# A change to a kernel

A Trainium2 kernel in raw Bass. Each change is traced through the code before it is run; then its result is given, and at the end why.

## The inputs

From the reference program:

~~~python
D_MODEL = 1024
BATCH = 1
SEQ = 128
DEPTH = 2
DEC_BATCH = 1
DEC_SEQ = 512
PAST_LEN = 128
GRID_W = 64
CHUNK = 128
N_EVEN = (DEPTH + 1) // 2
N_ODD = DEPTH // 2
N_SUB = 3
D_FF = 2816
EPS = 1e-6
ROPE_THETA = 10000.0
A_GROUPS = 4
A_DIM = 128
A_WIDTH = A_GROUPS * A_DIM
B_HEADS = 8
B_KV = 2
HEAD_DIM = 64
B_WIDTH = B_HEADS * HEAD_DIM
IN_EVEN = 2 * A_WIDTH + B_WIDTH + 2 * B_KV * HEAD_DIM
MIX_EVEN = A_WIDTH + B_WIDTH
EVEN_SPLITS = (A_WIDTH, 2 * A_WIDTH, 2 * A_WIDTH + B_WIDTH, 2 * A_WIDTH + B_WIDTH + B_KV * HEAD_DIM)
C_HEADS = 4
C_DK = 128
C_DV = 128
C_WIDTH = C_HEADS * C_DV
N_DIR = 2
N_GATES = N_DIR * 2 * C_HEADS
D_GROUPS = 4
D_DIM = 128
D_WIDTH = D_GROUPS * D_DIM
IN_ODD = 2 * C_HEADS * C_DK + 2 * C_WIDTH + N_GATES + D_WIDTH
MIX_ODD = C_WIDTH + D_WIDTH
ODD_SPLITS = (C_HEADS * C_DK, 2 * C_HEADS * C_DK, 2 * C_HEADS * C_DK + C_WIDTH,
              2 * C_HEADS * C_DK + 2 * C_WIDTH, 2 * C_HEADS * C_DK + 2 * C_WIDTH + N_GATES)
~~~

The reference program's inputs, by name, type and shape:

~~~text
x_prompt: float32 [1, 128, 1024]
x_sample: float32 [1, 512, 1024]
c: float32 [1, 1024]
cache_k: float32 [1, 1, 128, 2, 64]
cache_v: float32 [1, 1, 128, 2, 64]
state_C: float32 [1, 1, 2, 4, 128, 128]
state_n: float32 [1, 1, 2, 4, 128]
state_m: float32 [1, 1, 2, 4]
c_ctx: float32 [1024]
norm_gain: float32 [2, 3, 1024]
w_mod: float32 [2, 1024, 9216]
b_mod: float32 [2, 9216]
ffn_w_in: float32 [2, 2, 1024, 5632]
ffn_w_out: float32 [2, 2, 2816, 1024]
w_in_even: float32 [1, 1024, 1792]
w_out_even: float32 [1, 1024, 1024]
spatial_w: float32 [1, 4, 128, 128]
spatial_b: float32 [1, 4, 128]
sgu_gain: float32 [1, 4, 128]
q_gain: float32 [1, 64]
k_gain: float32 [1, 64]
w_in_odd: float32 [1, 1024, 2576]
b_gate_odd: float32 [1, 2, 2, 4]
w_out_odd: float32 [1, 1024, 1024]
~~~

## The kernel

This version passes the check below. Parts that the changes do not touch are left out, as marked.

~~~python
import concourse.bass as bass
from concourse import mybir
from contextlib import ExitStack
import numpy as np
F32 = mybir.dt.float32
F32R = mybir.dt.float32r
ALU = mybir.AluOpType
ACT = mybir.ActivationFunctionType
AX = mybir.AxisListType
P = 128
D = 1024
KT = D // P
# ... lines 13 to 17 left out
DEPTH = 2
# ... lines 19 to 43 left out
QUAD = 4
# ... lines 45 to 49 left out
MC = DEPTH * N_MOD // P
# ... lines 51 to 55 left out
def trunk(nc, a, out):
    with ExitStack() as ctx:
        sems = {}
        def sem(name):
            sems[name] = ctx.enter_context(nc.semaphore(name))
            return sems[name]
# ... lines 62 to 122 left out
        first_turn = place("first_turn", [P, MOD_TILES, MOD_ROWS], at=WORK + 5120)
        bank2 = [ctx.enter_context(nc.psum_tensor(f"banks{2 * i}_{2 * i + 1}", [P, 2, 512], F32)) for i in range(4)]
        bank = [bank2[i // 2][:, i % 2, :] for i in range(8)]
        MODB = 4
        FIRST_SUM_BANK = (4, 1, 1, 1)
        X_BY_ACT = (0, 2)
        ROWS_AFTER = 6
        HEAD_LEAD = GRAIN_BUFS - 1
        SUM_LESS = ((0, 0), (0, 1), (1, 0))
        SUM_BANK = (6, 7)
        token_sums = [bank[b][:, HALF:HALF + len(SUM_TILES)] for b in SUM_BANK]
        inverse_of = [bank[b][:, 0:HALF] for b in SUM_BANK]
# ... lines 135 to 143 left out
        mod_first_in = [sem(f"mod_first_in{r}") for r in range(QUAD)]
# ... lines 145 to 158 left out
        p5_kept = sem("p5_kept")
        u2_kept = sem("u2_kept")
        c11_done = sem("c11_done")
        c12_done = sem("c12_done")
        c22_done = sem("c22_done")
        z_ready = sem("z_ready")
        sums_of_forms_ready = sem("sums_of_forms_ready")
        form12_hi = sem("form12_hi")
        form12_lo = sem("form12_lo")
        first_sum = sem("first_sum")
        first_silu = sem("first_silu")
        first_prod = sem("first_prod")
# ... lines 171 to 188 left out
        scaled_ready = sem("scaled_ready")
# ... lines 190 to 197 left out
        HD, NH, NKV = HEAD_DIM, B_HEADS, B_KV
# ... lines 199 to 250 left out
        OUT_SPLITS = {6: 9, 14: 10}
        FIRST_WHOLE = 6
# ... lines 253 to 384 left out
        h_done = sem("h_done")
        st_taken = sem("st_taken")
        gate_dve_abs = sem("gate_dve_abs")
        h_final = sem("h_final")
# ... lines 389 to 391 left out
        GROUPS = [(0, 0), (0, 1)]
        for i in range(TT - 1):
            GROUPS += [(1 + i, 0), (TT - 1 - i, 1)]
        NG = len(GROUPS)
        SEEN = [sum(g[0] == t for g in GROUPS[:n]) for n, (t, _) in enumerate(GROUPS)]
# ... lines 397 to 403 stand in the diff
        SAME_TILE = [n > 0 and GROUPS[n][0] == GROUPS[n - 1][0] for n in range(NG)]
        def tiles_until(n):
            return sum(not same for same in SAME_TILE[:n + 1])
        def nd_view(n):
            return bank2[1 if n == NG - 1 else 2][:, :, :].rearrange("p b (j c) -> p b j c", j=2)
        def nd_of(n, h):
            return bank[(2 if n == NG - 1 else 4) + h // 2][:, h % 2 * 2 * P:h % 2 * 2 * P + P + 1]
# ... lines 411 to 522 left out
        BY_PRODUCTS = [kind for kind in range(FIRST_KIND, DEPTH * 3 * N_SUB) if kind not in BY_ADDING]
# ... lines 524 to 533 left out
        for kind in range(FIRST_KIND, DEPTH * 3 * N_SUB):
# ... lines 535 to 580 left out
        def first_rows(n, kt):
            if n < QUAD - 1:
# ... lines 583 to 586 left out
        def scaled_done(n, kt, hf):
            if n == 0:
                return 4 * (kt // 2) + 2 * hf + kt % 2 + 1
            return 2 * KT * n + KT * hf + kt + 1
# ... lines 591 to 599 left out
        def z_part(f, kts, hf):
            z11, z21, z12_, z22_ = quadrants(f)
            tile = ((z11, z12_), (z21, z22_))[kts.start // HK][hf]
            return tile[:, kts.start % HK:kts.start % HK + kts.stop - kts.start, :]
# ... lines 604 to 644 left out
        MIX_NORMS = (1, 4)
        def mod_col(v, layer, kind, kt):
            return mod[:, v, bass.ds((layer * 3 * N_SUB + kind) * KT + kt, 1)]
# ... lines 648 to 656 left out
        def _(sp):
# ... lines 658 to 688 left out
            def rows_free(f):
                sp.wait_ge(scaled_ready, 2 * KT * (norm_at[f] + 1))
                if f == 0:
                    sp.wait_ge(first_kept, QUAD)
# ... lines 693 to 702 left out
            def ffn(f):
                for d in range(DOUBLES):
                    last, c = last_of_chunk(d), chunk_of(d)
                    for where in windows_of(f, d)[1:]:
                        load_window(f, where)
                    added = ADDED[f].get(c) if last else None
# ... lines 709 to 713 left out
                    if last:
# ... lines 715 to 719 left out
                    if last:
# ... lines 721 to 725 left out
                    if last and d + 1 < DOUBLES:
# ... lines 727 to 730 left out
                    if last and d + 1 < DOUBLES:
# ... lines 732 to 831 left out
            def load_first(n):
                if n == QUAD - 1:
                    sp.wait_ge(mod_first_sum, 1)
                for j in range(2):
                    c0 = j * D + n * (MOD_COLS // 2)
                    src, cols = w_mod[0][:, :, c0:c0 + MOD_COLS // 2], slice(j * MOD_COLS // 2, (j + 1) * MOD_COLS // 2)
                    if n < QUAD - 1:
# ... lines 839 to 869 left out
        def _(pe):
            def split_product(outs, w3, v3, first, last, onto_read=False):
                for i, (w, v) in enumerate(((0, 0), (0, 1), (1, 0))):
                    for o, cols in outs:
                        ins = pe.matmul(o, w3[w], v3[v][cols], start=first and i == 0, stop=last and i == 2,
                                        skip_group_check=onto_read)
                return ins
            def free_parts(f, d, t):
# ... lines 878 to 883 left out
                elif t == 1:
# ... lines 885 to 888 left out
                elif t == 2:
                    pe.wait_ge(prod_done, 22 * f + 2 * d)
                elif t == 3:
                    pe.wait_ge(p5_kept, done + 2)
                elif t == 4:
                    pe.wait_ge(p1_kept, done + 2)
            def free_part(f, d, t, s):
# ... lines 896 to 898 left out
                elif t == 5:
                    pe.wait_ge(u2_kept, n)
                elif t == 6:
# ... lines 902 to 909 left out
            def plain_part(f, hf, k, g, s):
# ... lines 911 to 913 left out
                if s == 0:
                    if k >= HK:
                        pe.wait_ge(form_lo[2 + hf], HK * f + k % HK + 1)
                    elif hf == 0:
# ... lines 918 to 927 left out
                elif k == KT - 1:
# ... lines 929 to 941 left out
            def opening_double(next_sums):
                for n in range(QUAD):
# ... lines 944 to 947 left out
                    if n + 1 < QUAD:
# ... lines 949 to 952 left out
                pe.wait_ge(first_kept, QUAD)
# ... lines 954 to 995 left out
            def mod_products(f, half):
                for kind, kt in grains_of(half):
# ... lines 998 to 1001 left out
                    for b in range(QUAD):
# ... lines 1003 to 1005 left out
            def mix_products(m, grains):
                pe.wait_ge(mix_mod_in, 16 * KT * (m + 1))
                for kt in grains:
                    for b in range(QUAD):
# ... lines 1010 to 1014 left out
            def acc_sums(f, kind):
                pe.wait_ge(mod_added, adds_before(kind) + 2 * KT)
                bank_free(f, kind)
                for v in range(2):
                    for b in range(QUAD):
# ... lines 1020 to 1141 left out
            def wide_part(unit, group, t, second):
# ... lines 1143 to 1152 left out
                elif second:
# ... lines 1154 to 1163 left out
            def fresh_token_units():
                pe.wait_ge(lo_ready, EU + 1)
                for kt in range(KT):
                    if kt == 2:
                        half_sums(1, 1)
                    elif kt == HK - 1:
# ... lines 1170 to 1199 left out
            def even_pe():
# ... lines 1201 to 1205 left out
                for t in range(TT):
                    if t == 0:
                        pe.wait_ge(tok_kept_dve, TT)
                    elif t == 2:
                        pe.wait_ge(kind_kept, MIX_KINDS[0] - FIRST_KIND + 1)
                    elif t >= 3:
# ... lines 1212 to 1228 left out
                for m, (u, i) in enumerate(((5, 0), (5, 1), (6, 0), (7, 0))):
                    if m == 0:
                        pe.wait_ge(tok_kept_dve, 2 * TT)
                    elif m == 1:
# ... lines 1233 to 1247 left out
                for n in range(3):
                    if n == 0:
                        pe.wait_ge(spatial_gated, 3)
                    elif n == 2:
# ... lines 1252 to 1258 left out
                def scores(u):
# ... lines 1260 to 1268 left out
                    elif u == 2:
                        pe.wait_ge(turn_kept_dve, 4)
                        pe.wait_ge(turn_kept_act, 4)
                    elif u == HK:
# ... lines 1273 to 1337 left out
                for u in range(PAIRS + 2):
# ... lines 1339 to 1344 left out
                    if u in EARLY_PIECES and u < FIRST_WHOLE:
# ... lines 1346 to 1348 left out
                    if u in EARLY_PIECES and u >= FIRST_WHOLE:
# ... lines 1350 to 1361 left out
            def odd_pe():
                def fresh_pairs(unit):
# ... lines 1364 to 1370 left out
                    for hf in range(2):
                        if hf == 0:
                            pe.wait_ge(lo_ready, unit + 1)
                        for kt in range(KT):
                            if hf == 0:
                                if kt == 2:
                                    half_sums(4, 1)
                                elif kt == HK - 1:
# ... lines 1379 to 1425 left out
                for t in range(TT):
                    if t == 0:
                        pe.wait_ge(gate_dve, 1)
                    elif t == 3:
                        pe.wait_ge(gate_dve, 3)
                    elif t == 4:
# ... lines 1432 to 1473 left out
                def token_transform(g):
                    def turned_by(t, s, rows, table, first, last):
                        return pe.matmul(quarter_bank(g)[:, rows, :], uv[:, t, g, s * P:(s + 1) * P], table,
                                         start=first, stop=last)
# ... lines 1478 to 1490 left out
                def bcast(n):
# ... lines 1492 to 1494 left out
                    elif n == 1:
                        pe.wait_ge(k_kept_dve, 2)
                    elif n == 2:
# ... lines 1498 to 1518 left out
                def numerators(n):
# ... lines 1520 to 1524 left out
                    elif n < NG - 1:
                        pe.wait_ge(h_done, n)
                    if n >= 4:
                        pe.wait_ge(st_taken, n - 1)
                    elif given:
# ... lines 1530 to 1556 left out
                            ins = pe.matmul(bank[7][:, h:h + 1], k_h, v_w[:, c, h, P:P + 1], start=True, stop=True)
                    ins.then_inc(st_ready, 1)
                def turn_hidden(i):
                    t, n = H_TURNS[i]
# ... lines 1561 to 1568 stand in the diff
                pe.wait_ge(uv_kept_act, TT)
                pe.wait_ge(uv_kept_dve, TT)
                pe.wait_ge(tile_kept_act, 8)
                token_transform(0)
# ... lines 1573 to 1582 left out
                for n in range(NG):
                    if n + 1 < NG:
                        keys_queries(n + 1)
                    numerators(n)
                    if n + SETS < NG:
# ... lines 1588 to 1591 left out
                def last_turns():
                    for i in range(2, TT):
                        turn_hidden(i)
                    pe.wait_ge(h_done, NG)
# ... lines 1596 to 1605 left out
            for n in range(2 * TT):
# ... lines 1607 to 1613 left out
                elif n >= 4:
# ... lines 1615 to 1628 left out
            def first_sums_of(n):
                sums = bank[FIRST_SUM_BANK[n]][:, 0:MOD_TILES * MOD_ROWS]
                pe.wait_ge(mod_first_in[n], 16 * 2 if n < QUAD - 1 else 16 * 4)
                if n > 0:
                    pe.wait_ge(first_kept, n)
                for kt in range(KT):
                    cols = first_rows(n, kt).rearrange("p (m b c) -> p b m c", b=QUAD, c=MOD_ROWS)
                    for b in range(QUAD):
# ... lines 1637 to 1652 left out
        def _(act):
# ... lines 1654 to 1660 left out
            def item_hi(f, d, t):
                if d == 0:
                    act.wait_ge(raw_in[t // 2], RAW_COUNT["in", f, d, t // 2])
                elif t in (0, 2):
                    act.wait_ge(raw_in[t // 2], RAW_COUNT["in", f, d, t // 2])
                elif t < 6:
# ... lines 1667 to 1693 left out
            def shift_tile(n, view, kt, hf):
                l, j = divmod(n, N_SUB)
                act.wait_ge(scaled_ready, scaled_done(n, kt, hf))
                v, cols = HALF_PIECES[hf][-1]
                act.activation(view[:, cols], view[:, cols], ACT.Identity, scale=mod_col(v, l, 3 * j + 1, kt),
                               bias=mod_col(v, l, 3 * j, kt)).then_inc(z_ready, 1)
            def shifted_whole(n, kt, hf):
                act.wait_ge(z_ready, scaled_done(n, kt, hf))
                if hf == 0:
                    act.wait_ge(prompt_shifted, KT * n + kt + 1)
            def shift_half(n, view, kt, hf):
                shift_tile(n, view, kt, hf)
                shifted_whole(n, kt, hf)
            def tail_squares(n, x_before, between, after_first):
                sqrt_table()
# ... lines 1709 to 1716 left out
            def mix_norm(n, unit, x_before):
# ... lines 1718 to 1720 left out
                def rounded(kt, hf):
                    shifted_whole(n, kt, hf)
# ... lines 1723 to 1744 left out
                    rounded(kt, 1)
            def form_high(n, f, kt, hf):
                kts = slice(kt, kt + 1)
# ... lines 1748 to 1754 stand in the diff
                    act.activation(b_hi[:, 0, kts, :], view, ACT.Copy).then_inc(form_hi[0], 1)
                else:
                    act.activation(b_hi[:, 5, kts, :], view, ACT.Copy).then_inc(form12_hi, 1)
# ... lines 1758 to 1802 left out
            def opening_norm():
                for n in range(QUAD):
# ... lines 1805 to 1834 left out
                part_done(f, d, 4, s)
                act.wait_ge(hid_lo_done, n - 1)
                act.activation(work[:, s, 1, :], role(d, s, "A"), ACT.Copy).then_inc(u2_kept, 1)
            def double(f, d):
# ... lines 1839 to 1844 stand in the diff
                    for s in range(2):
                        keep_p5(f, d, s)
                item_hi(f, d, 4)
                if d not in (2, 3):
# ... lines 1849 to 1854 left out
                if not last and d > 2:
# ... lines 1856 to 1860 left out
                if last and not late_weights:
                    out_hi(f, c, 0)
                elif d > 2 and not last:
# ... lines 1864 to 1871 left out
                if last:
# ... lines 1873 to 1875 left out
                for s in range(2):
                    keep_hidden(f, d, s)
                    if s == (1 if d <= 2 else 0) and not last:
                        item_hi(f, d + 1, 3)
                if last:
# ... lines 1881 to 1887 left out
            def ffn(f, after):
                for d in range(1, DOUBLES):
# ... lines 1890 to 1893 left out
                    for u in range(KT):
# ... lines 1895 to 1898 left out
                        elif d + 1 < DOUBLES:
                            item_hi(f, d + 1, u - HK)
                        elif after[1] == "mix":
                            if u == 5:
                                split_hi(FFN_AT[f] + FFN_ITEMS, "mix")
                        elif after[1] == "in" and u == HK:
# ... lines 1905 to 1911 left out
                elif after[1] == "in":
# ... lines 1913 to 1922 left out
            def even_act():
# ... lines 1924 to 1934 left out
                def split(i):
                    split_hi(EU + i, "mix" if i not in (6, 7) else "one")
                n_qk = TT * (NH + NKV)
                for i in (2, 3, 4):
                    split(i)
                roots(1, slice(0, n_qk), 1.0 / HD)
                split(5)
# ... lines 1942 to 1944 left out
                for t in range(TT):
# ... lines 1946 to 1949 left out
                    if t == 1:
                        split(6)
# ... lines 1952 to 1960 left out
                split(7)
# ... lines 1962 to 1969 left out
                split(8)
# ... lines 1971 to 1997 left out
                for u in range(PAIRS + 2):
                    if u in OUT_SPLITS and u != FIRST_WHOLE:
                        split(OUT_SPLITS[u])
                    if 1 <= u <= PAIRS:
                        keep_turned(2 * u - 2)
                    if u < PAIRS:
                        exps(2 * u)
# ... lines 2005 to 2013 stand in the diff
                        keep_values((u - 2) // (NH // 2))
                base = out_base(1) - KT
                for i, d in enumerate(LATE):
                    if i == 1:
                        split(11)
# ... lines 2019 to 2023 left out
            def odd_act():
# ... lines 2025 to 2030 left out
                def split(i):
                    split_hi(OU + i, "mix")
# ... lines 2033 to 2036 left out
                split(2)
# ... lines 2038 to 2043 left out
                split(3)
# ... lines 2045 to 2048 left out
                for i in range(4, 10):
                    split(i)
                keep(12)
                keep(13)
                split(10)
# ... lines 2054 to 2067 left out
                split(11)
# ... lines 2069 to 2086 left out
                def values(n):
                    if n in STATE_GROUPS:
                        t, d = GROUPS[n]
                        c = n % SETS
                        last = P - 1 if d == 0 else 0
                        act.wait_ge(intra_done, n + 1)
                        for h in range(CH):
                            ins = act.activation(v_w[:, c, h, :], v_one[:, t, h, :], ACT.Copy,
                                                 scale=w_intra[:, c, h, last:last + 1])
# ... lines 2096 to 2110 left out
                for n in range(SETS, NG):
# ... lines 2112 to 2114 left out
                act.wait_ge(h_final, TT)
# ... lines 2116 to 2119 left out
            for l in range(DEPTH):
# ... lines 2121 to 2165 left out
        def _(pool):
            for n in range(1, DEPTH * N_SUB):
                l, j = divmod(n, N_SUB)
                for kt in range(KT):
                    view = scaled(slice(kt, kt + 1), 0) if n in MIX_NORMS else z_part(norm_at.index(n), slice(kt, kt + 1), 0)
                    pool.wait_ge(scaled_ready, scaled_done(n, kt, 0))
                    cols = view[:, 0, 0:T_CTX]
                    pool.tensor_scalar(cols, cols, mod_col(0, l, 3 * j + 1, kt), mod_col(0, l, 3 * j, kt), ALU.mult, ALU.add)\
                        .then_inc(prompt_shifted, 1)
        @block.vector
        def _(dve):
# ... lines 2177 to 2181 left out
            def split_lo_part(unit, part):
                dve.wait_ge(hi_ready, unit + 1)
                ks = slice(part * KT, (part + 1) * KT)
                low, raw, high = (view[:, ks] for view in (split_view(w_lo, "mix", parity(unit)), raw_view("mix", parity(unit)),
# ... lines 2186 to 2189 left out
            def item_lo(f, d, t):
                dve.wait_ge(hi_ready, in_ev(f, d, t) + 1)
                q = in_slot(d, t)
                dve.tensor_tensor(ring_in(w_lo, q), operand(d, t), ring_in(w_hi, q).bitcast(F32), ALU.subtract).then_inc(lo_ready, 1)
# ... lines 2194 to 2198 left out
            def weight_sum(f, d, i):
# ... lines 2200 to 2207 left out
                out_, in0, in1, op = ((a21, a21, a22, ALU.add), (a11, a21, a11, ALU.subtract), (a12, a12, a11, ALU.subtract),
                                      (a12, a22, a11, ALU.subtract))[i]
                dve.tensor_tensor(out_, in0, in1, op).then_inc(sums_done, 1)
            def add_pieces(layer, j, d, banks, hfs):
                for hf, v, cols, in_bank in PIECES:
                    if hf in hfs:
                        xs = x[:, d, cols]
                        ins = dve.scalar_tensor_tensor(out=xs, in0=bank[banks[hf]][:, in_bank],
                                                       scalar=mod_col(v, layer, 3 * j + 2, d), in1=xs,
                                                       op0=ALU.mult, op1=ALU.add)
# ... lines 2218 to 2225 left out
            def add_sq_half(n, d, hf):
                dve.wait_ge(squared, kept_squares(n, d, hf))
                dve.wait_ge(square_added, kept_squares(n, d, hf) - 1)
                dve.tensor_tensor(ss[:, half_of(hf)], ss[:, half_of(hf)], squares[:, d % 2, half_of(hf)], ALU.add).then_inc(square_added, 1)
            def keep_kind(kind):
# ... lines 2231 to 2234 left out
                for half in range(2):
# ... lines 2236 to 2239 left out
                    chain.inc(dve.tensor_tensor(mod_tmp[:, :, :], mod_turn[:, :, 0:2].rearrange("p m v -> p v m"),
                                                mod_add[:, cols].unsqueeze(1).to_broadcast([P, 2, KT // 2]), ALU.add))
                    chain.wait()
                    chain.inc(dve.tensor_tensor(mod[:, :, cols], mod_tmp[:, :, :],
                                                mod_mul[:, cols].unsqueeze(1).to_broadcast([P, 2, KT // 2]), ALU.mult))
                    chain.wait()
                dve.sem_inc(kind_kept, 1)
            def add_grains(kind, first, n):
                for i in range(first, first + n):
# ... lines 2249 to 2257 left out
                    if kt == 0:
                        ins = dve.tensor_scalar(acc, grain[q], c_of, None, ALU.mult)
                    else:
                        dve.wait_ge(mod_added, count - 1)
                        ins = dve.scalar_tensor_tensor(out=acc, in0=grain[q], scalar=c_of, in1=acc, op0=ALU.mult, op1=ALU.add)
# ... lines 2263 to 2266 left out
            def scale_half(n, view, kts, hf):
# ... lines 2268 to 2272 left out
                dve.tensor_tensor(view, x[:, kts, half_of(hf)],
                                  inverse.unsqueeze(1).to_broadcast([P, kts.stop - kts.start, HALF]), ALU.mult).then_inc(scaled_ready, kts.stop - kts.start)
            def shift_prompt(n, view, kts):
                l, j = divmod(n, N_SUB)
                for i, kt in enumerate(range(kts.start, kts.stop)):
                    dve.wait_ge(scaled_ready, scaled_done(n, kt, 0))
                    cols = view[:, i, 0:T_CTX]
                    dve.tensor_scalar(cols, cols, mod_col(0, l, 3 * j + 1, kt), mod_col(0, l, 3 * j, kt), ALU.mult, ALU.add)\
# ... lines 2281 to 2323 left out
            def scale_form(n, f, kts, hf):
                scale_half(n, z_part(f, kts, hf), kts, hf)
            def low_form(f, kts, hf):
                ks = slice(kts.start % HK, kts.start % HK + kts.stop - kts.start)
                view = z_part(f, kts, hf)
                if kts.start < HK and hf == 1:
                    dve.wait_ge(form12_hi, HK * f + ks.stop)
                    dve.tensor_tensor(b_lo[:, 1, ks, :], view, b_hi[:, 5, ks, :].bitcast(F32), ALU.subtract)\
                        .then_inc(form12_lo, ks.stop - ks.start)
                else:
                    t = 0 if kts.start < HK else 2 + hf
                    dve.wait_ge(form_hi[t], HK * f + ks.stop)
                    dve.tensor_tensor(b_lo[:, t, ks, :], view, b_hi[:, t, ks, :].bitcast(F32), ALU.subtract)\
# ... lines 2337 to 2343 left out
            def sum_forms(n, f):
# ... lines 2345 to 2347 left out
                def gated(s, hf):
                    value = bank[PLAIN_BANKS[hf][1][s]][:, 0:HALF]
                    ins = dve.tensor_tensor(work[:, s, hf, :], work[:, s, hf, :], value, ALU.mult)
# ... lines 2351 to 2359 left out
                if f == 0:
                    item_lo(f, 1, 0)
# ... lines 2362 to 2364 left out
                if f > 0:
                    item_lo(f, 1, 0)
                item_lo(f, 1, 1)
# ... lines 2368 to 2376 left out
                item_lo(f, 1, 2)
# ... lines 2378 to 2382 left out
                item_lo(f, 1, 3)
                weight_sum(f, 1, 3)
            def norm_by_half(n, f, last_half, middle):
# ... lines 2386 to 2392 left out
                item_lo(f, 0, 2)
                low(slice(4, 5), 0)
                item_lo(f, 0, 3)
# ... lines 2396 to 2399 left out
                    scale(slice(kt, kt + 2), 1)
                    low(slice(kt - 2, kt), 1)
                low(slice(6, 8), 1)
                sum_forms(n, f)
# ... lines 2404 to 2414 stand in the diff
                        shift_first(kt)
# ... lines 2416 to 2430 stand in the diff
                k, n = 2 * d - sum(CHUNKS[:chunk_of(d)]), 22 * f + 2 * d
                dve.wait_ge(prod_done, n + s + 1)
                dve.wait_ge(hid_hi_done, n + s + 1)
                dve.tensor_tensor(hid_lo[:, k + s, :], work[:, s, 0:2, :].rearrange("p a b -> p (a b)"),
# ... lines 2435 to 2440 left out
            def add_p2(f, d, s):
                part_done(f, d, 2, s)
                dve.wait_ge(p1_kept, pairs_before(f, d) + s + 1)
                dve.tensor_tensor(work[:, s, 0, :], work[:, s, 0, :], role(d, s, "B"), ALU.add).then_inc(c11_done, 1)
            def clear_ss():
                chain.inc(dve.memset(ss[:, :], 0.0))
            def add_sq(n, d, c):
# ... lines 2448 to 2453 left out
                dve.tensor_tensor(ss[:, :], ss[:, :], squares[:, c, :], ALU.add).then_inc(square_added, 1)
            def double(f, d):
                last = last_of_chunk(d)
                c = chunk_of(d)
                n = 22 * f + 2 * d
# ... lines 2459 to 2464 stand in the diff
                item_lo(f, d, 5)
                if d == 1:
                    form_low(f, 6, quadrants(f)[1][:, :, :])
                for s in range(2):
                    add_p2(f, d, s)
                item_lo(f, d, 6)
                if not last and d > 2:
                    item_lo(f, d + 1, 0)
                for s in range(2):
                    dve.wait_ge(u2_kept, done + s + 1)
                    dve.tensor_tensor(work[:, s, 1, :], work[:, s, 1, :], role(d, s, "C"), ALU.add).then_inc(c12_done, 1)
                if d <= 2:
# ... lines 2477 to 2489 stand in the diff
                            weight_sum(f, d + 1, 1)
                if late_weights:
                    out_lo(f, c, 0)
# ... lines 2493 to 2499 stand in the diff
                    item_lo(f, d + 1, 2)
                    if d > 2:
                        weight_sum(f, d + 1, 2)
                for s in range(2):
                    dve.wait_ge(silu_done, n + s + 1)
                    part_done(f, d, 6, s)
                    dve.tensor_tensor(work[:, s, 0, :], work[:, s, 0, :], role(d, s, "A"), ALU.mult)
                    dve.wait_ge(c22_done, done + s + 1)
                    dve.tensor_tensor(work[:, s, 1, :], work[:, s, 1, :], work[:, s, 2, :], ALU.mult).then_inc(prod_done, 1)
# ... lines 2509 to 2512 left out
                if last and c == len(CHUNKS) - 1:
                    clear_ss()
                for s in range(2):
                    low_hidden(f, d, s)
                    if s == (1 if d <= 2 else 0) and not last:
                        item_lo(f, d + 1, 3)
                if last:
# ... lines 2520 to 2525 left out
            def lead_step(f, d, u):
                if u == 5:
                    weight_sum(f, d, 0)
                item_lo(f, d, u - HK)
                if u == 5:
                    weight_sum(f, d, 1)
                elif u == 6:
                    weight_sum(f, d, 2)
                elif u == 7 and d > 0:
                    weight_sum(f, d, 3)
            def ffn(f, after, fills=lambda: None):
                l, h = divmod(f, 2)
                for d in range(1, DOUBLES):
# ... lines 2539 to 2547 left out
                    for u in range(KT - TAIL if tail else KT):
# ... lines 2549 to 2557 left out
                        elif not final:
                            lead_step(f, d + 1, u)
                        elif after[1] == "mix":
                            if u == 5:
                                split_lo(FFN_AT[f] + FFN_ITEMS, "mix")
                        elif after[1] == "in":
                            if u == HK:
                                item_lo(f + 1, 0, 0)
# ... lines 2566 to 2578 left out
                else:
                    norm_by_half(after[0], f + 1, last_half, lambda: item_lo(f + 1, 0, 1))
# ... lines 2581 to 2583 left out
            def mix_updates(n, layer, unit, f):
# ... lines 2585 to 2593 left out
                item_lo(f, 0, 0)
                item_lo(f, 0, 1)
# ... lines 2596 to 2616 left out
            def even_dve():
                n_qk = TT * (NH + NKV)
                def split(i):
                    split_lo(EU + i, "mix" if i not in (6, 7) else "one")
# ... lines 2621 to 2626 left out
                def squares_of(src, n, at):
                    do(dve.tensor_tensor(scratch(n), src, src, ALU.mult))
                    return dve.tensor_reduce(stat[:, at:at + n], scratch(n), AX.X, ALU.add)
                def apply(src, n, at, gain, t):
                    do(dve.tensor_tensor(src, src, stat[:, at:at + n].unsqueeze(2).to_broadcast([P, n, HD]), ALU.mult))
                    ins = dve.tensor_tensor(src, src, qk_gain[:, gain, :].unsqueeze(1).to_broadcast([P, n, HD]), ALU.mult)
                    if t > 0:
# ... lines 2634 to 2636 left out
                        chain.inc(dve.tensor_tensor(turn[:, :, 0:half], src[:, :, half:HD], sin[:, :, 0:half], ALU.mult))
                        do(dve.tensor_tensor(turn[:, :, half:HD], src[:, :, 0:half], sin[:, :, half:HD], ALU.mult))
                        do(dve.tensor_tensor(src, src, cos, ALU.mult))
                        ins = dve.tensor_tensor(src, src, turn, ALU.add)
# ... lines 2641 to 2643 left out
                split(2)
                keep_kind(MIX_KINDS[0])
                clear_ss()
                split(3)
                for t in range(TT):
                    keep_queries(t)
                split(4)
                dve.wait_ge(tok_kept_dve, 2 * TT)
                for t in range(TT):
                    do(squares_of(q_heads(t), NH, t * NH))
                    last = squares_of(k_heads(t), NKV, TT * NH + t * NKV)
                    if t < TT - 1:
                        do(last)
                last.then_inc(stat_ready, 1)
                split(5)
# ... lines 2659 to 2664 left out
                for t in range(TT):
                    if t == 2:
                        split(6)
                    last = apply(q_heads(t), NH, t * NH, 0, t)
                    if t < TT - 1:
                        do(last)
                last.then_inc(qk_done, 1)
# ... lines 2672 to 2674 left out
                for t in range(TT):
                    src = v_gate[:, t, :].rearrange("p (g c) -> p g c", g=A_GROUPS)
                    scale = gate_stat[:, t * A_GROUPS:(t + 1) * A_GROUPS].unsqueeze(2).to_broadcast([P, A_GROUPS, A_DIM])
                    ins = dve.tensor_tensor(src, src, scale, ALU.mult)
                ins.then_inc(qk_done, 1)
                split(7)
                def gate_spatial(g):
# ... lines 2682 to 2686 left out
                    do(dve.scalar_tensor_tensor(out=sg, in0=flat, scalar=rows_t[:, 64 + g:65 + g],
                                                in1=spatial_bias[:, g, :].unsqueeze(1).to_broadcast([P, TT, P]),
                                                op0=ALU.mult, op1=ALU.add))
                def gate_hidden(g):
                    dve.wait_ge(u_gate_kept, g + 1)
                    dve.tensor_tensor(u_gate[:, g, :], u_gate[:, g, :], rot[:, :], ALU.mult).then_inc(spatial_gated, 1)
# ... lines 2693 to 2695 left out
                def keep_turn(n):
# ... lines 2697 to 2699 left out
                    else:
                        ins = turned_out(lambda dst, src: dve.tensor_scalar(dst, src, -HD ** -0.5, None, ALU.mult), n)
# ... lines 2702 to 2705 left out
                split(8)
# ... lines 2707 to 2721 left out
                def normalise(i):
# ... lines 2723 to 2726 left out
                    dve.tensor_scalar(prob[:, i % PROBS, 0:n], prob[:, i % PROBS, 0:n], soft[:, 2, c:c + 1], None,
                                      ALU.mult).then_inc(prob_ready, 1)
# ... lines 2729 to 2735 left out
                for u in range(PAIRS + 3):
                    if u - 1 in OUT_SPLITS:
                        split(OUT_SPLITS[u - 1])
# ... lines 2739 to 2752 left out
                for i, d in enumerate(LATE):
# ... lines 2754 to 2758 left out
                    if i == 2:
                        split(11)
                    add_sq(2, i, i % 2)
                item_lo(1, 0, 0)
                item_lo(1, 0, 1)
# ... lines 2764 to 2772 left out
            def odd_dve():
                def split(i):
                    split_lo(OU + i, "mix")
                def keep(f):
                    odd_tile_ready(dve, f)
                    dst, scale = (k_f, DK ** -0.5) if f < 8 else (d_f, 1.0)
                    for hf, cols in halves():
                        ins = dve.tensor_scalar(dst[:, f % 4, cols], bank[odd_bank(f) + hf][:, 0:HALF], scale, None, ALU.mult)
# ... lines 2781 to 2796 left out
                split(2)
                split(3)
# ... lines 2799 to 2801 left out
                do(dve.tensor_tensor(gates[:, :, :], sums[:, :, 0, :], gate_bias[:, :].unsqueeze(1).to_broadcast([P, TT, 16]),
                                     ALU.add))
                do(dve.tensor_tensor(gates[:, :, :], gates[:, :, :], sums[:, :, 1, :], ALU.add))
                for d in range(2):
                    f = gate_v[:, :, d, 1, :]
                    ins = dve.scalar_tensor_tensor(out=gate_abs[:, :, d, :], in0=f, scalar=-1.0, in1=f, op0=ALU.mult, op1=ALU.max)
# ... lines 2808 to 2815 left out
                split(4)
                keep(6)
                keep(7)
                split(5)
# ... lines 2820 to 2825 left out
                split(6)
                for t in range(TT):
                    keep_v(t)
                split(7)
# ... lines 2830 to 2842 left out
                for d in range(2):
# ... lines 2844 to 2846 left out
                    for t, nxt in [(0, None)] + list(zip(order[:-1], order[1:])):
# ... lines 2848 to 2850 left out
                        do(dve.tensor_tensor(dst, top, col_view(log_f, d, t), ALU.add))
                dve.tensor_copy(gate_abs[:, 1, 0, :], gate_abs[:, 0, 0, :]).then_inc(gate_dve, 1)
                split(8)
                keep(10)
                keep(11)
                split(9)
# ... lines 2857 to 2859 left out
                for i in range(2):
                    chain.inc(dve.tensor_tensor(quarters[:, :, i, :], quarter(i), quarter(i + 2), ALU.add))
                    chain.inc(dve.tensor_tensor(quarters[:, :, 2 + i, :], quarter(i), quarter(i + 2), ALU.subtract))
                chain.wait()
                dve.tensor_tensor(quarter(0), quarters[:, :, 0, :], quarters[:, :, 1, :], ALU.add)
# ... lines 2865 to 2868 left out
                dve.tensor_tensor(m_rows[:, 1, :], m_rows[:, 0, :], b_rows[:, :], ALU.add).then_inc(gate_dve, 1)
                split(10)
                for n in range(1, UV, 2):
                    dve.wait_ge(uv_ready, n + 1)
                    keep_spectrum(n, dve.tensor_copy,
                                  lambda dst, src: dve.tensor_scalar(dst, src, -1.0, None, ALU.mult)).then_inc(uv_kept_dve, 1)
# ... lines 2875 to 2883 left out
                def token_low(g):
                    dve.wait_ge(four_hi, g + 1 if g == 0 else g + 2)
                    dve.scalar_tensor_tensor(out=by_quarter(hid_lo[:, 4 + g, T_CTX:T]), in0=quarter_bank(g),
                                             scalar=(T_LAT * D_DIM) ** -0.5,
                                             in1=by_quarter(hid_hi[:, 4 + g, T_CTX:T].bitcast(F32)),
                                             op0=ALU.mult, op1=ALU.subtract).then_inc(four_lo, 1)
                def exponents(n):
# ... lines 2891 to 2896 left out
                    for h in range(CH):
                        r = row_of(t, d, h)
                        ins = dve.scalar_tensor_tensor(out=w_intra[:, n % SETS, h, :],
                                                       in0=bank[BCAST_BANK[n % SETS]][:, h * P:(h + 1) * P],
                                                       scalar=ab[:, 0, r:r + 1], in1=masks[:, d, :],
                                                       op0=ALU.subtract, op1=ALU.add)
                    ins.then_inc(x_ready, 1)
                def weigh(n):
# ... lines 2905 to 2909 left out
                    dve.tensor_tensor(q_w[:, n % 2, :, :], q_f[:, :, t * P:(t + 1) * P], w_prev[:, c, :, :], ALU.mult)
                    dve.wait_ge(qk_ready, tiles_until(n))
                    dve.tensor_tensor(a_t[:, n % 2, :], w_intra[:, c, :, :].rearrange("p h t -> p (h t)"), bank[2][:, :], ALU.mult)\
                        .then_inc(a_ready, 1)
                def invert_den(n):
# ... lines 2915 to 2918 left out
                    if n == NG - 1:
                        dve.wait_ge(h_done, n)
                    raw = nd_view(n)[:, :, :, P]
                    do(dve.scalar_tensor_tensor(out=den_pairs(den[:, :]), in0=raw, scalar=-1.0, in1=den_pairs(col_view(e_m, d, t)),
                                                op0=ALU.mult, op1=ALU.max))
                    do(dve.tensor_tensor(den_pairs(den[:, :]), den_pairs(den[:, :]), raw, ALU.max))
                    do(dve.reciprocal(den[:, :], den[:, :]))
                def finish(n):
                    t, d = GROUPS[n]
                    if SEEN[n]:
                        dve.wait_ge(h_done, n)
                        for h in range(CH):
                            ins = dve.scalar_tensor_tensor(out=h_tok[:, t, h, :], in0=nd_of(n, h)[:, 0:P], scalar=den[:, h:h + 1],
                                                           in1=h_tok[:, t, h, :], op0=ALU.mult, op1=ALU.add)
                    else:
                        ins = dve.tensor_tensor(h_tok[:, t, :, :].rearrange("p (b j) c -> p b j c", b=2), nd_view(n)[:, :, :, 0:P],
                                                den_pairs(den[:, :]).unsqueeze(3).to_broadcast([P, 2, 2, P]), ALU.mult)
                    ins.then_inc(h_done, 1)
                def update_state(n):
# ... lines 2938 to 2948 left out
                    else:
                        last = P - 1 if d == 0 else 0
                        for h in range(CH):
                            ins = dve.scalar_tensor_tensor(out=state[:, d, h, :], in0=state[:, d, h, :],
                                                           scalar=w_prev[:, c, h, last:last + 1],
                                                           in1=bank[6 + h // 2][:, h % 2 * 2 * P:h % 2 * 2 * P + P + 1],
                                                           op0=ALU.mult, op1=ALU.add)
# ... lines 2956 to 2958 left out
                dve.scalar_tensor_tensor(out=hid_lo[:, 4:8, 0:T_CTX], in0=bank[3][:, :].rearrange("p (g t) -> p g t", g=D_GROUPS),
                                         scalar=(T_CTX * D_DIM) ** -0.5, in1=hid_hi[:, 4:8, 0:T_CTX].bitcast(F32),
                                         op0=ALU.mult, op1=ALU.subtract).then_inc(four_lo, 1)
# ... lines 2962 to 2964 left out
                split(11)
# ... lines 2966 to 2969 left out
                for n in range(NG):
                    if n + 1 < NG:
# ... lines 2972 to 2974 left out
                    if n + SETS < NG:
                        exponents(n + SETS)
                    update_state(n)
                for i, (t, _) in enumerate(H_TURNS):
                    dve.wait_ge(h_turned, i + 1)
                    cols = slice(t * P, (t + 1) * P)
                    dve.tensor_tensor(o_f[:, :, cols], o_f[:, :, cols], bank[H_BANK[i]][:, :].rearrange("p (h c) -> p h c", c=P),
                                      ALU.mult).then_inc(h_final, 1)
# ... lines 2983 to 3006 left out
            for l in range(DEPTH):
# ... lines 3008 to 3010 left out
            add_v = mod_add[:, :].rearrange("p (s k c) -> p s k c", s=DEPTH * N_SUB, k=3)
            mul_v = mod_mul[:, :].rearrange("p (l j k c) -> p l j k c", l=DEPTH, j=N_SUB, k=3)
            mul_s = mod_mul[:, :].rearrange("p (s k c) -> p s k c", s=DEPTH * N_SUB, k=3)
            chain.inc(dve.tensor_scalar(add_v[:, :, 1, :], add_v[:, :, 1, :], 1.0, None, ALU.add))
# ... lines 3015 to 3017 left out
            def keep_first(n):
# ... lines 3019 to 3024 left out
                for v in range(2):
                    chain.inc(dve.tensor_tensor(mod_tmp[:, v, :].rearrange("p (j k) -> p j k", j=2),
                                                first_turn[:, :, v].rearrange("p (j k) -> p j k", j=2), pair(mod_add), ALU.add))
                chain.wait()
                for v in range(2):
                    chain.inc(dve.tensor_tensor(pair(mod[:, v, :]), mod_tmp[:, v, :].rearrange("p (j k) -> p j k", j=2),
                                                pair(mod_mul), ALU.mult))
# ... lines 3032 to 3053 left out
    after = (k[:, None] > k[None, :]).astype(np.float32)
# ... lines 3055 to 3076 left out
~~~

## The check

Each version is built for the chip and then run in the instruction-level simulator with its race detector on. The run must end, and the outputs must be finite and agree with the reference within bounds. A version can fail by a data race, a semaphore race, a deadlock, NaN or inf, wrong values, a read of memory that it has not written, or a refusal by the build. The simulator fills memory that was never written with NaN and refuses most reads of bytes that still belong to an earlier tile.

## Change 1, to the kernel above

~~~diff
--- before.py
+++ after.py
@@ -397,7 +397,7 @@
         STATE_GROUPS = [n for n in range(NG) if n < NG - 2]
         BCAST_BANK = (0, 1, 3)
         H_TURNS = [(t, n) for n, (t, _) in enumerate(GROUPS) if SEEN[n]]
-        H_BANK = (6, 7, 6, 7, 6)
+        H_BANK = (6, 7, 4, 5, 6)
         UV = 2 * TT
         HALF_SPECTRUM = P // 2 + 1
         K_TURNS = TT + 2
@@ -1561,8 +1561,10 @@
                     pe.wait_ge(h_done, n + 1)
                     if i < 2:
                         pe.wait_ge(st_taken, len(STATE_GROUPS))
+                    elif i < 4:
+                        pe.wait_ge(h_done, NG - 1)
                     else:
-                        pe.wait_ge(h_final, i - 1)
+                        pe.wait_ge(h_final, 1)
                     for h in range(CH):
                         ins = pe.transpose(bank[H_BANK[i]][:, h * P:(h + 1) * P], h_tok[:, t, h, :], ident[:, :])
                     ins.then_inc(h_turned, 1)
@@ -1748,7 +1750,10 @@
                 view = z_part(f, kts, hf)
                 if n == 0:
                     act.wait_ge(first_kept, kt // 2 + 1)
-                shift_half(n, view[:, 0, :], kt, hf)
+                if n == 0 and hf == 1 and kt >= KT - 2:
+                    shifted_whole(n, kt, hf)
+                else:
+                    shift_half(n, view[:, 0, :], kt, hf)
                 if kt >= HK:
                     act.activation(b_hi[:, 2 + hf, kt - HK:kt - HK + 1, :], view, ACT.Copy).then_inc(form_hi[2 + hf], 1)
                 elif hf == 0:
@@ -1839,6 +1844,7 @@
                 last = last_of_chunk(d)
                 c = chunk_of(d)
                 late_weights = last and f == 0 and c == 0
+                sums_behind = d <= 2 or f == 2 * DEPTH - 1
                 for s in range(2):
                     keep_p1(f, d, s)
                 if d in (2, 3):
@@ -2005,9 +2011,10 @@
                         exps(2 * u + 1)
                     if u == FIRST_WHOLE - 1:
                         keep_values(0)
-                        split(OUT_SPLITS[FIRST_WHOLE])
                     if 1 <= u <= PAIRS:
                         keep_turned(2 * u - 1)
+                    if u == FIRST_WHOLE - 1:
+                        split(OUT_SPLITS[FIRST_WHOLE])
                     if u < 2:
                         keep_turn(6 + 2 * u)
                     if u > FIRST_WHOLE and (u - 2) % (NH // 2) == NH // 2 - 1:
@@ -2404,11 +2411,14 @@
             def opening_norm(keep_first):
                 def shift_first(kt):
                     shift_prompt(0, z_part(0, slice(kt, kt + 1), 0), slice(kt, kt + 1))
+                def shift_second(kt):
+                    dve.wait_ge(scaled_ready, scaled_done(0, kt, 1))
+                    view = z_part(0, slice(kt, kt + 1), 1)[:, 0, :]
+                    dve.tensor_scalar(view, view, mod_col(1, 0, 1, kt), mod_col(1, 0, 0, kt), ALU.mult, ALU.add).then_inc(z_ready, 1)
                 def scale_pair(n):
                     for hf in range(2):
                         scale_form(0, 0, slice(2 * n, 2 * n + 2), hf)
                 scale_pair(0)
-                scale_pair(1)
                 for n in range(QUAD):
                     keep_first(n)
                     for kt in (2 * n, 2 * n + 1):
@@ -2416,15 +2426,17 @@
                     for kt in (2 * n, 2 * n + 1):
                         if n == 0:
                             item_lo(0, 0, kt)
+                        elif n == QUAD - 1:
+                            shift_second(kt)
                         low_form(0, slice(kt, kt + 1), 0)
-                    if n in (1, 2):
+                    if n == 2:
+                        item_lo(0, 0, 3)
+                    if n < QUAD - 1:
                         scale_pair(n + 1)
                     if n == 1:
                         item_lo(0, 0, 2)
                     low_form(0, slice(2 * n, 2 * n + 2), 1)
-                    if n == 1:
-                        item_lo(0, 0, 3)
-                    elif n == 2:
+                    if n == 2:
                         first_form_sum(0)
                 sum_forms(0, 0)
             def low_hidden(f, d, s):
@@ -2459,6 +2471,7 @@
                 done = pairs_before(f, d)
                 kind_done = kind_done_at(f, d)
                 late_weights = last and f == 0 and c == 0
+                sums_behind = d <= 2 or f == 2 * DEPTH - 1
                 item_lo(f, d, 4)
                 if d == 1:
                     form_low(f, 5, quadrants(f)[2][:, :, :])
@@ -2477,13 +2490,13 @@
                     item_lo(f, d + 1, 0)
                 if last and not late_weights:
                     out_lo(f, c, 0)
-                elif d > 2 and not last:
+                elif not sums_behind and not last:
                     weight_sum(f, d + 1, 0)
                 for s in range(2):
                     part_done(f, d, 5, s)
                     dve.wait_ge(p5_kept, done + s + 1)
                     dve.tensor_tensor(work[:, s, 2, :], work[:, s, 2, :], role(d, s, "A"), ALU.add).then_inc(c22_done, 1)
-                    if not last and d > 2:
+                    if not last and not sums_behind:
                         if s == 0:
                             item_lo(f, d + 1, 1)
                         else:
@@ -2493,7 +2506,7 @@
                 if last:
                     out_lo(f, c, 1)
                 else:
-                    if d <= 2:
+                    if sums_behind:
                         weight_sum(f, d + 1, 0)
                         item_lo(f, d + 1, 1)
                         weight_sum(f, d + 1, 1)
~~~

### Trace

1. The diff, in order.
- `H_BANK` becomes (6, 7, 4, 5, 6). `turn_hidden` waits on `h_done` for i = 2, 3 and on `h_final >= 1` for i = 4.
- ACT `form_high`: for n = 0, hf = 1, kt 6 and 7, the shift is dropped and only `shifted_whole` remains (wait on `z_ready`).
- ACT `double`: a new local, `sums_behind`.
- ACT `even_act`: `split(9)` at u = 5 moves behind `keep_turned(9)`.
- DVE `opening_norm`: new `shift_second`, which increments `z_ready`. `scale_pair(1)` moves into n = 0, and `item_lo(0,0,3)` moves into n = 2.
- DVE `double`: weight sums 0 and 1 and `item_lo(f,d+1,1)` come later when f = 3.

2. `H_BANK`. TT = 5, since 128 + 512 tokens make five tiles of 128. GROUPS is (0,0),(0,1),(1,0),(4,1),(2,0),(3,1),(3,0),(2,1),(4,0),(1,1), so NG = 10. H_TURNS is (0,1),(3,6),(2,7),(4,8),(1,9). For i = 2 the transposes write bank 4. `nd_of` puts groups 0 to 8 in banks 4 and 5 and group 9 in banks 2 and 3. Can group 8 still be read there? `pe.wait_ge(h_done, NG - 1)` needs 9 increments. `finish(8)` gives the ninth, and `invert_den(8)` precedes it with its results consumed by it. That closes both banks against numerator readers. For i = 4, bank 6 was last read by the DVE multiply for i = 0, and that multiply's `h_final` increment is the first, so `h_final >= 1` is exact. DVE alone is seen to increment it.

3. Next users of banks 4 and 5 after the turns: PE lines 1596 to 1605 and the body of `quarter_bank` are left out. Whether something there writes bank 4 or 5 before `h_final` reaches 4 cannot be read from the printed lines, so no finding rests on it.

4. ACT `form_high`. With n = 0, `scaled_done(0, kt, hf)` = 4*(kt//2) + 2*hf + kt%2 + 1. For (6,0), (7,0), (6,1), (7,1) it gives 13, 14, 15, 16. Before the change `shift_tile` on ACT made every increment, `.then_inc(z_ready, 1)`, and `shifted_whole` then waited `act.wait_ge(z_ready, scaled_done(n, kt, hf))`. One engine making the increments in that order gave each value a single meaning. Now ACT makes 1 to 14, and `shift_second` on DVE makes two more.
Question: can DVE's increment for (6,1) arrive before ACT's for (6,0) or (7,0)?

5. DVE at n = 3 runs `keep_first(3)`, then the `shift_first` calls for 6 and 7, then `shift_second(6)`, `low_form(6, hf 0)`, `shift_second(7)`, `low_form(7, hf 0)`. The waits ahead of `shift_second(6)`:
- `shift_prompt` waits only on `scaled_ready`, which DVE raises itself.
- `shift_second` waits on `scaled_ready >= 15`, already raised by `scale_pair(3)` at n = 2.
- The last earlier wait on ACT's forms is `low_form(0, slice(4, 6), 1)`, on `form_hi[3] >= 2`. That proves ACT has finished (5,1), so `z_ready` is 12.

Nothing orders it after ACT's (6,0). ACT's (6,0) starts on `first_kept >= 4`, raised around `keep_first(3)`. The insides of `keep_first` are left out, but they cannot wait for (6,0), which waits for them.

6. The first trip of that pair, by value. `z_ready` is 12. ACT issues the (6,0) shift and waits for 13. DVE issues (6,1) with an increment. If DVE's lands first, 13 is reached while ACT's shift of (6,0) is in flight. `prompt_shifted >= 7` is met by `shift_first(6)`, which touches only the first T_CTX columns and says nothing about ACT's piece. ACT then copies `view` into `b_hi[:, 2, 2:3, :]` from bytes that its own activation may not have written back.

7. The second trip. Suppose (6,0) did land first, giving 13. ACT makes its copy (`form_hi[2]`), issues the (7,0) shift and waits for 14. DVE's (6,1) increment also makes 14. Does any printed line put ACT's (7,0) before or after it? `low_form(6, hf 0)` waits for `form_hi[2] >= 3`, but it stands after `shift_second(6)` and holds back only `shift_second(7)`. So both orders are open, and the wait for 14 can pass on (6,1) alone while (7,0) is unfinished.
The pair as a whole: values 13 and 14 can each be supplied by either of two engines with no order between them. Waits for 15 and 16 stay sound, because ACT's two increments plus DVE's two in order are all needed by then.

8. Does ACT's queue order alone cover the copy? The Trainium skill says the ScalarE queue is strict FIFO. It states no completion order between two ACT instructions through SBUF, and for DVE it shows a same-engine read after write going stale without a semaphore. The code's own wait on `z_ready` is what protects this read, and that wait has become ambiguous.

9. `shift_second` otherwise. Its operands are SBUF tensors and [P,1] scalars, legal on DVE. The scaled half is covered by `scaled_ready`. `mod` for kinds 0 and 1 comes from `keep_first(3)`, and `shift_first` reads the other v of the same columns at the same point. hf = 1 covers tokens 320 to 639, all v = 1, so the whole view takes one scalar pair.

10. The moved `scale_pair` calls. At n = 0, `low_form(0:2, hf 1)` needs `form12_hi >= 2`, which needs `scaled_ready` only up to 4, given by `scale_pair(0)`. At n = 1 the second pair was scaled at n = 0, and likewise after that, so no cycle appears. `item_lo` 2 still precedes 3, which keeps the meaning of `lo_ready`.

11. `sums_behind`, f = 3, d > 2, not last. The order before was sum 0, item 1, sum 1, item 2, sum 2. The new branch gives sum 0, item 1, sum 1, then `item_lo(f, d + 1, 2)` and sum 2. The counts on `sums_done` and `lo_ready` keep their order, and `c22_done` depends on none of them. The ACT copy of the name has no printed use.

12. `split(9)` behind `keep_turned(9)` on ACT: DVE takes the low part only at its u = 7 (`u - 1 in OUT_SPLITS`), so the printed consumers come later. PE lines 1350 to 1361 are left out.

13. Weighing. The PSUM change and the reordered sums hold on the printed lines. The fault is `z_ready`: two engines raise it, their increments for (6,0), (7,0) and (6,1) are unordered, and ACT's waits for 13 and 14 can be met by the wrong one. The stale copy of `view` is its consequence. The ambiguity exists on every schedule as a missing order, so the forecast is a semaphore race, in the opening norm, ahead of any data effect.

Verdict before the run: it fails with a semaphore race (chance of passing: 7 in 100).

### Result

The version failed with a semaphore race.

~~~text
SemaphoreRace: Activation (I-18042) waits for semaphore $138 z_ready >= 13, which can be met by Activation (I-18040) (incremented it to 13) and also by DVE (I-21629) (incremented it to 14): on hardware the wait may pass after either.
~~~

## Trying a fix

Step 6 found this: I-18042 is ACT's wait for 13 after its (6,0) shift, I-18040. DVE's I-21629, `shift_second(6)`, reached 14 in this run but could supply 13. Each DVE increment must follow every lower count, including ACT's 14 from step 7.

~~~diff
--- before.py
+++ after.py
@@ -2414,4 +2414,5 @@
                 def shift_second(kt):
                     dve.wait_ge(scaled_ready, scaled_done(0, kt, 1))
+                    dve.wait_ge(z_ready, scaled_done(0, kt, 1) - 1)
                     view = z_part(0, slice(kt, kt + 1), 1)[:, 0, :]
                     dve.tensor_scalar(view, view, mod_col(1, 0, 1, kt), mod_col(1, 0, 0, kt), ALU.mult, ALU.add).then_inc(z_ready, 1)
~~~

DVE waits for 14 before making 15, then for 15 before making 16, so ACT alone supplies 13 and 14. ACT's (6,0) and (7,0) need `first_kept`, `scaled_ready` and `prompt_shifted`, all supplied earlier by DVE, so no printed cycle appears. ACT's left-out opening order is likely (6,0), (7,0), then half 1. The main remaining risk is a hidden conflict over banks 4 and 5 in the left-out PE tail. Chance of passing: 77 in 100.

The patched version passed the check.

The patched version passed, which confirms the `z_ready` fault and its cure; it was not run on a chip. "must follow every lower count" is stricter than the rule even while both engines share `z_ready`: a DVE increment that a wait does not count is also safe when it is ordered after that wait. The patch gives up an overlap: both DVE shifts and `low_form(6, hf 0)` now wait for ACT's (7,0). The source of `first_kept` and the ACT order were guesses at left-out lines. No run tested the bank hunk alone.

## Why change 1 failed

The rule, from the counting: a wait on a shared count is sound only if the value proves the increments it stands for. In the starting kernel ACT alone raised `z_ready` here, in the order of its waits, so each value had one source.

A chip can be harmed: ACT could copy a shift still in flight. The Trainium skill (VectorE) says the compiler treats a same-engine read after write as needing a semaphore. Stale bytes on a chip: not run.

The trace in hindsight. Steps 4 to 7 decided it: two engines raise `z_ready`, and 13 and 14 each have two sources.

Step 7 is false in "Waits for 15 and 16 stay sound, because ACT's two increments plus DVE's two in order are all needed by then". 15 is 12 plus three: (6,0), (6,1) and (7,1) reach it without (7,0), since `shift_second(7)` is held only by `form_hi[2] >= 3`. 15 does still imply (6,1) if DVE finishes in order. Only 16 needs all four. In the patched version DVE's wait for 14 puts (7,0) first, which closes this too.

Step 3 left the later use of banks 4 and 5 open on unseen lines. Step 9 rested on unprinted values of `HALF` and `HALF_PIECES`. The patched version keeps the bank hunk unaltered and adds only a wait to `shift_second`, so its operands and scalars stand; the check accepted both together, and a chip was not run.

To carry over. When part of a counted sequence moves to another engine, list every increment of its semaphore and test whether each waited value can be reached by a different subset before the wait has passed. Then order each increment that a wait does not count after that wait or after the increments it counts, or give the moved part its own semaphore, let its readers wait on that, and lower the later counts by what moved.
